# Hybrid network: conv, SSD, attention with delta rule, FFNs, PEER experts

A Trainium2 kernel in raw Bass, and a series of changes to it. Each change is traced through the code, then its result is given.

`build` runs six phases in Python, and each phase appends instructions to one list per engine; the engines replay these lists at the end. `put` gives each counted instruction one increment of its engine's semaphore and returns a token that later instructions name as a wait. `P.dma` returns a token on a slot's semaphore, 16 counts per load, and weights stream on the `sp` queue into a ring of slab buffers. PSUM is cut into eight `Bank` objects, mostly drawn through a `Ring`, and each bank's `free` list holds the tokens that its next writer must wait for. The residual stays in `xT` until `peer`, which transposes it into the memory of `hT`, adds the expert output to it and stores the sum to `out`.

## The inputs

The reference program's inputs, by name, type and shape:

~~~text
x: float32 [1, 512, 1024]
c: float32 [1, 1024]
ada_w: float32 [1024, 12288]
ada_b: float32 [12288]
norm_g: float32 [2, 4, 1024]
a_w_in: float32 [1, 1024, 3072]
a_conv_w: float32 [1, 3, 1024]
a_w_out: float32 [1, 1024, 1024]
m_w_in: float32 [1, 1024, 6176]
m_conv_w: float32 [1, 4, 4096]
m_conv_b: float32 [1, 4096]
m_dt_bias: float32 [1, 32]
m_a_log: float32 [1, 32]
m_d: float32 [1, 32]
m_norm_g: float32 [1, 2048]
m_w_out: float32 [1, 2048, 1024]
f_w_in: float32 [2, 1024, 5632]
f_w_out: float32 [2, 2816, 1024]
c_2: float32 [1, 1024]
w_ada_2: float32 [1, 1024, 6144]
b_ada_2: float32 [1, 6144]
norm1_gain_2: float32 [1, 1024]
w_in_2: float32 [1, 1024, 3592]
attn_q_gain_2: float32 [1, 64]
attn_k_gain_2: float32 [1, 64]
attn_rel_bias_2: float32 [1, 8, 257]
attn_out_gain_2: float32 [1, 512]
dn_conv_w_2: float32 [1, 4, 1536]
dn_a_log_2: float32 [1, 4]
dn_dt_bias_2: float32 [1, 4]
dn_out_gain_2: float32 [1, 128]
w_out_2: float32 [1, 1024, 1024]
norm2_gain_2: float32 [1, 1024]
peer_w_query_2: float32 [1, 1024, 2048]
peer_query_gain_2: float32 [1, 256]
peer_sub_keys_1_2: float32 [1, 128, 128]
peer_sub_keys_2_2: float32 [1, 128, 128]
peer_expert_down_2: float32 [1, 16384, 1024]
peer_expert_up_2: float32 [1, 16384, 1024]
~~~

## The kernel

This version passes the check below. Parts that the changes do not touch are left out, as marked.

~~~python
from contextlib import ExitStack
import concourse.bass as bass
from concourse import mybir
ALU = mybir.AluOpType
ACT = mybir.ActivationFunctionType
F32 = mybir.dt.float32
U32 = mybir.dt.uint32
I32 = mybir.dt.int32
AX_X = mybir.AxisListType.X
D = 1024
S = 512
KD = 8
FF = 2816
KF = 22
EPS = 1e-6
NSLAB = 3
SLAB = 4096
GRING = 12
GG = 4
_COLS = [("c", 8), ("adab", 96), ("ng", 64), ("acw", 24), ("mcw", 128), ("mcb", 32), ("mng", 16),
         ("md", 16), ("c2", 8), ("adab2", 48), ("n1", 8), ("n2", 8), ("aog", 4), ("qg", 1), ("kg", 1),
         ("dcw", 48), ("dog", 1), ("pqg", 2), ("mdt", 1), ("mal", 1), ("dal", 1), ("ddt", 1)]
COL = {}
_at = 0
for _n, _k in _COLS:
    COL[_n] = _at
    _at += _k
NCOL = _at
LEVELS = [1, 2, 4, 8, 16, 32, 64]
CIDENT, CTRI, CTRIS, CBLK, CONES, CGT, CLEV = 0, 1, 2, 3, 4, 5, 6
NCONST = 6 + len(LEVELS)
class Bank:
    def __init__(self, ap, sem=None):
        self.ap = ap
        self.sem = sem
        self.uses = 0
        self.free = []
class Ring:
    def __init__(self, banks):
        self.banks = banks
        self.n = 0
    def next(self):
        b = self.banks[self.n % len(self.banks)]
        self.n += 1
        return b
class Program:
    def __init__(self, nc, ctx):
        self.nc = nc
        self.ctx = ctx
        self.q = {e: [] for e in ("pe", "act", "dve", "pool", "sp")}
        self.sem = {e: ctx.enter_context(nc.semaphore("s_" + e)) for e in ("pe", "act", "dve", "pool")}
        self.n = {e: 0 for e in self.sem}
        self.nsem = 0
        self.stores = []
    def put(self, eng, fn, *waits, quiet=False):
        flat = []
        for w in waits:
            if w is None:
                continue
            flat.extend(w if isinstance(w, list) else [w])
        if quiet:
            self.q[eng].append((fn, flat, None, 0))
            return None
        self.n[eng] += 1
        self.q[eng].append((fn, flat, self.sem[eng], 1))
        return (self.sem[eng], self.n[eng])
    def new_sem(self):
        self.nsem += 1
        return self.ctx.enter_context(self.nc.semaphore(f"d{self.nsem}"))
    def dma(self, eng, out, in_, *waits, slot=None, store=False):
        if slot is None:
            slot = Bank(None, self.new_sem())
        slot.uses += 1
        flat = []
        for w in waits:
            if w is not None:
                flat.extend(w if isinstance(w, list) else [w])
        self.q[eng].append((lambda e: e.dma_start(out, in_), flat, slot.sem, 16))
        tok = (slot.sem, 16 * slot.uses)
        if store:
            self.stores.append(tok)
        return tok
# ... lines 83 to 95 left out
def build(nc, t, out):
    ctx = ExitStack()
    with ctx:
        P = Program(nc, ctx)
        put = P.put
        arena = ctx.enter_context(nc.sbuf_tensor("arena", [128, 53000], F32))
        psum = ctx.enter_context(nc.psum_tensor("psum", [128, 8, 512], F32))
        at = [0]
        def take(n):
            a = at[0]
            at[0] += n
            assert at[0] <= 53000, at[0]
            return arena[:, a:a + n]
# ... lines 109 to 118 left out
        BASE = at[0]
        banks = [Bank(psum[:, i, :]) for i in range(8)]
        ring = Ring(banks)
        def cc(name, i=0, n=1):
            a = COL[name] + i
            return col[:, a:a + n]
# ... lines 125 to 129 left out
        gt_ = const[:, CGT, :]
        def mm(o, pairs, *waits, start=True, stop=True, skip=False):
            n = len(pairs)
            for i, (a, b) in enumerate(pairs):
                def f(e, a=a, b=b, i=i):
                    return e.matmul(o, a, b, start=start and i == 0, stop=stop and i == n - 1,
                                    skip_group_check=skip)
                tok = put("pe", f, *(waits if i == 0 else ()), quiet=i < n - 1)
            return tok
        def tr(o, i_, p, *waits):
            return put("pe", lambda e: e.transpose(o, i_, ident[0:p, 0:p]), *waits)
        def act(o, i_, func, *waits, bias=0.0, scale=1.0, accum=None):
            def f(e):
                k = {} if accum is None else {"accum_out": accum}
                return e.activation(o, i_, func, bias=bias, scale=scale, **k)
            return put("act", f, *waits)
        def tt(o, a, b, op, *waits, eng="dve"):
            return put(eng, lambda e: e.tensor_tensor(o, a, b, op), *waits)
        def ts(o, a, s1, op0, *waits, s2=None, op1=None, eng="dve"):
            def f(e):
                if op1 is None:
                    return e.tensor_scalar(o, a, s1, None, op0)
                return e.tensor_scalar(o, a, s1, s2, op0, op1)
            return put(eng, f, *waits)
        def stt(o, a, s, b, op0, op1, *waits):
            return put("dve", lambda e: e.scalar_tensor_tensor(out=o, in0=a, scalar=s, in1=b, op0=op0, op1=op1),
                       *waits)
        def vmax(o, i_, *waits):
            return put("dve", lambda e: e.max(o, i_), *waits)
        def vindex(o, m, i_, *waits):
            return put("dve", lambda e: e.max_index(o, m, i_), *waits)
        def vdrop(o, m, i_, *waits):
            return put("dve", lambda e: e.match_replace(o, m, i_, -3.0e38), *waits)
        def vcopy(o, i_, *waits):
            return put("dve", lambda e: e.tensor_copy(o, i_), *waits)
        def recip(o, i_, *waits):
            return put("dve", lambda e: e.reciprocal(o, i_), *waits)
        def red(o, i_, op, *waits):
            return put("dve", lambda e: e.tensor_reduce(o, i_, AX_X, op), *waits)
        def slab(src, k=8, w=512):
            b = slabs.next()
            dst = b.ap[:, 0:k * w]
            tok = P.dma("sp", dst, src, b.free, slot=b)
            return b, dst.rearrange("p (k n) -> p k n", k=k), tok
# ... lines 174 to 195 left out
        def mods(n):
            for _ in range(n):
                if pending:
                    mod_slab(pending.pop(0))
        def mods_until(j):
            while pending and pending[0] <= j:
                mod_slab(pending.pop(0))
# ... lines 203 to 218 left out
        def shift(i, k):
            return mod[:, 24 * i + k:24 * i + k + 1]
        def pre(i, k):
            return der[:, 24 * i + k:24 * i + k + 1]
        def post(i, k):
            return der[:, 24 * i + 8 + k:24 * i + 9 + k]
        def sq_stat(bank, src, k, n, mat, *waits):
            b = tmp.next()
            t1 = act(b.ap, src, ACT.Square, b.free, *waits)
            t2 = mm(bank.ap, [(mat, b.ap)], t1, t_const, bank.free if k == 0 else None,
                    start=k == 0, stop=k == n - 1)
            b.free = [t2]
            return t1, t2
        def rstd(bank, tok, n, dst=None, dfree=None):
            if dst is None:
                r = rst.next()
                dst, dfree = r.ap, r.free
            else:
                r = None
            t0 = ts(dst, bank.ap, 1.0 / n, ALU.mult, tok, dfree, s2=EPS, op1=ALU.add)
            bank.free = [t0]
            t1 = act(dst, dst, ACT.Ln, t0)
            t2 = act(dst, dst, ACT.Exp, t1, scale=-0.5)
            return r, dst, t2
        h_free = [[] for _ in range(8)]
        def pre_norm(i, t_sh):
            bank = ring.next()
            for k in range(8):
                _, tok = sq_stat(bank, xT[:, k, :], k, 8, ones, xtok[k])
            r, ra, tr_ = rstd(bank, tok, D)
            toks = []
            for k in range(8):
                t1 = stt(hT[:, k, :], xT[:, k, :], pre(i, k), ra, ALU.mult, ALU.mult, tr_, t_sh, xtok[k], h_free[k])
                t2 = act(hT[:, k, :], hT[:, k, :], ACT.Identity, t1, bias=shift(i, k))
                toks.append(t2)
            r.free = [t1]
            return toks
        def out_proj(src_slabs, rhs, rhs_tok, yT, evac_free, norm=True, half=None, t_post=None):
            stat = banks[7]
            pend = None
            for g in range(2):
                bs = [ring.next() for _ in range(4)]
                for si, (src, k0, nk) in enumerate(src_slabs[g]):
                    b, w, tw = slab(src, nk)
                    last = si == len(src_slabs[g]) - 1
                    for m in range(4):
                        tok = mm(bs[m].ap, [(w[:, k, m * 128:(m + 1) * 128], rhs(k0 + k)) for k in range(nk)],
                                 tw, rhs_tok[k0:k0 + nk], bs[m].free if si == 0 else None,
                                 start=si == 0, stop=last)
                        if last:
                            kk = 4 * g + m
                            if norm:
# ... lines 271 to 276 left out
                                def pend(kk=kk, sb=sb, t2=t2):
                                    t3 = mm(stat.ap, [(ones, sb.ap)], t2, stat.free if kk == 0 else None,
                                            start=kk == 0, stop=kk == 7)
                                    sb.free = [t3]
                                    return t3
                                ytok[kk] = t1
                            else:
                                t1 = stt(xT[:, kk, :], bs[m].ap, post(half, kk), xT[:, kk, :], ALU.mult, ALU.add,
                                         tok, t_post, xtok[kk])
                                bs[m].free = [t1]
                                xtok[kk] = [t1]
                    b.free = [tok]
                mods(1)
            if norm:
                tok = pend()
                r, ra, tr_ = rstd(stat, tok, D)
                for k in range(8):
                    b = tmp.next()
                    t1 = stt(b.ap, yT[:, k, :], post(half, k), ra, ALU.mult, ALU.mult, tr_, t_post, ytok[k], b.free)
                    t2 = tt(xT[:, k, :], xT[:, k, :], b.ap, ALU.add, t1, xtok[k])
                    b.free = [t2]
                    xtok[k] = [t2]
                r.free = [t1]
            return tok
        ytok = [None] * 8
        ring7 = Ring(banks[0:7])
        y_free = [[] for _ in range(8)]
        region_free = []
        def ffn(layer, half):
            nonlocal ring
            at[0] = BASE
            aT = take(KF * 512).rearrange("p (k n) -> p k n", k=KF)
            t_pre, t_post = derived(half)
            ht = pre_norm(half, t_pre)
            atok = [None] * KF
            for j in range(11):
                b, w, tw = slab(t["fin"][layer, j])
                for m in range(2):
                    kk = 2 * j + m
                    bg, bu = ring.next(), ring.next()
                    tg = mm(bg.ap, [(w[:, k, m * 128:(m + 1) * 128], hT[:, k, :]) for k in range(8)],
                            tw, ht, bg.free)
                    tu = mm(bu.ap, [(w[:, k, 256 + m * 128:256 + (m + 1) * 128], hT[:, k, :]) for k in range(8)],
                            bu.free)
                    sb = tmp.next()
                    t1 = act(sb.ap, bg.ap, ACT.Silu, tg, sb.free)
                    bg.free = [t1]
                    t2 = tt(aT[:, kk, :], bu.ap, sb.ap, ALU.mult, tu, t1, region_free)
                    bu.free = [t2]
                    sb.free = [t2]
                    atok[kk] = t2
                b.free = [tu]
                if j % 2 == 1:
                    mods(1)
            for k in range(8):
                h_free[k] = [tu]
            ring_keep = ring
            ring = ring7
            kg = [(0, 8), (8, 8), (16, 6)]
            tok = out_proj([[(t["fout"][layer, g, :, k0 * 512:(k0 + nk) * 512], k0, nk) for k0, nk in kg]
                            for g in range(2)], lambda k: aT[:, k, :], atok, hT, [[tu]] * 8, True, half, t_post)
            ring = ring_keep
            for k in range(8):
                h_free[k] = list(xtok[k])
            region_free[:] = [tok]
        def conv_mixer():
            nonlocal ring
# ... lines 344 to 350 left out
            for j in range(6):
                b, w, tw = slab(t["ain"][j])
                for m in range(4):
# ... lines 354 to 360 left out
                    elif j < 4:
# ... lines 362 to 366 left out
                        for tap, d in ((1, 1), (0, 2)):
                            t1 = stt(uT[:, kk, d:512], vT[:, kk, 0:512 - d], col[:, cw + 8 * tap + kk:cw + 8 * tap + kk + 1],
                                     uT[:, kk, d:512], ALU.mult, ALU.add, t1)
                        ut[kk] = t1
                    else:
# ... lines 372 to 374 left out
                mods(1)
            ring_keep = ring
            ring = ring7
            tok2 = out_proj([[(t["aout"][g], 0, 8)] for g in range(2)], lambda k: uT[:, k, :], ut, hT,
                            [[tok]] * 8, True, 0, t_post)
            ring = ring_keep
            for k in range(8):
                h_free[k] = list(xtok[k])
            region_free[:] = [tok2]
        def conv4(src_bank, dst, wcol, kk, ncol, tok, *waits, bias=None):
            w = lambda tap: col[:, wcol + ncol * tap + kk:wcol + ncol * tap + kk + 1]
            sb = tmp.next()
            if bias is None:
                t1 = act(sb.ap, src_bank.ap, ACT.Copy, tok, sb.free, scale=w(3))
            else:
                t1 = act(sb.ap, src_bank.ap, ACT.Identity, tok, sb.free, scale=w(3), bias=bias)
            for tap, d in ((2, 1), (1, 2), (0, 3)):
                t1 = stt(sb.ap[:, d:512], src_bank.ap[:, 0:512 - d], w(tap), sb.ap[:, d:512], ALU.mult, ALU.add, t1)
            src_bank.free = [t1]
            t2 = act(dst, sb.ap, ACT.Silu, t1, *waits)
            sb.free = [t2]
            return t2
        def softplus(dst, tmp3, *waits):
            e, u, v = tmp3
            t1 = act(e, dst, ACT.Abs, *waits)
            t2 = act(e, e, ACT.Exp, t1, scale=-1.0)
            t3 = ts(u, e, 2.0, ALU.add, t2)
            t4 = recip(u, u, t3)
            t5 = tt(e, e, u, ALU.mult, t4)
            t6 = tt(u, e, e, ALU.mult, t5)
            t7 = ts(v, u, 1.0 / 17.0, ALU.mult, t6)
            for n in (15, 13, 11, 9, 7, 5, 3):
                t7 = stt(v, v, 1.0 / n, u, ALU.add, ALU.mult, t7)
            t8 = stt(v, v, 1.0, e, ALU.add, ALU.mult, t7)
            t9 = ts(v, v, 2.0, ALU.mult, t8)
            return stt(dst, dst, 0.0, v, ALU.max, ALU.add, t9)
        def ssd_mixer():
            nonlocal ring
            at[0] = BASE
            xs = take(16 * 512).rearrange("p (k n) -> p k n", k=16)
            BT = take(8 * 512).rearrange("p (k n) -> p k n", k=8)
            CT = take(8 * 512).rearrange("p (k n) -> p k n", k=8)
            dtT = take(512)[0:32, :]
            daT = take(512)[0:32, :]
            sp3 = [tmp.next() for _ in range(3)]
            dttok = take(128).rearrange("p (c h) -> p c h", c=4)
            datok = take(128).rearrange("p (c h) -> p c h", c=4)
            cstok = take(128).rearrange("p (c h) -> p c h", c=4)
            wtok = take(128).rearrange("p (c h) -> p c h", c=4)
            cdec = take(128).rearrange("p (c h) -> p c h", c=4)
            nega = take(1)
            segb = [Bank(take(512)) for _ in range(2)]
            ceb = [Bank(take(512)) for _ in range(2)]
            cbm = [Bank(take(128)) for _ in range(2)]
# ... lines 429 to 437 left out
            b.free = [tok]
            t1 = act(dtT, bk.ap[0:32, :], ACT.Identity, tok, region_free, bias=cc("mdt")[0:32, :])
            bk.free = [t1]
            ta = act(nega[0:32, :], cc("mal")[0:32, :], ACT.Exp, region_free, t_col)
            ta = ts(nega[0:32, :], nega[0:32, :], -1.0, ALU.mult, ta)
            t2 = softplus(dtT, [s.ap[0:32, :] for s in sp3], t1, *[s.free for s in sp3])
            for s in sp3:
                s.free = [t2]
            t3 = ts(daT, dtT, nega[0:32, 0:1], ALU.mult, t2, ta, region_free)
            bk = ring.next()
            bk2 = ring.next()
            for c in range(4):
                q1 = tr(bk.ap[:, 32 * c:32 * c + 32], dtT[:, 128 * c:128 * c + 128], 32, t2, bk.free, t_const)
                q2 = tr(bk2.ap[:, 32 * c:32 * c + 32], daT[:, 128 * c:128 * c + 128], 32, t3, bk2.free)
            flat = lambda a: a.rearrange("p c h -> p (c h)")
            d1 = act(flat(dttok), bk.ap[:, 0:128], ACT.Copy, q1, region_free)
            d2 = act(flat(datok), bk2.ap[:, 0:128], ACT.Copy, q2, region_free)
            bk.free, bk2.free = [d1], [d2]
            b1, b2 = ring.next(), ring.next()
            q1 = mm(b1.ap[:, 0:128], [(tri, flat(datok))], d2, b1.free)
            q2 = mm(b2.ap[:, 0:128], [(ones, flat(datok))], d2, b2.free)
            q2 = mm(b2.ap[:, 128:256], [(gt_, flat(datok))])
            d3 = act(flat(cstok), b1.ap[:, 0:128], ACT.Copy, q1, region_free)
            d5 = act(flat(cdec), b2.ap[:, 0:128], ACT.Exp, q2, region_free)
            d4 = act(flat(wtok), b2.ap[:, 128:256], ACT.Exp, q2, region_free)
            b1.free, b2.free = [d3], [d4]
            tk = {}
            for j in range(8):
                b, w, tw = slab(t["mxbc"][j])
                for m in range(4):
                    n = 4 * j + m
                    dst, ct = (BT[:, n, :], 16 + n) if n < 8 else (CT[:, n - 8, :], 16 + n) if n < 16 else (xs[:, n - 16, :], n - 16)
                    bk = ring.next()
                    tok = mm(bk.ap, [(w[:, k, m * 128:(m + 1) * 128], hT[:, k, :]) for k in range(8)],
                             tw, ht, bk.free)
                    tk[n] = conv4(bk, dst, COL["mcw"], ct, 32, tok, region_free, bias=cc("mcb", ct))
                b.free = [tok]
                if j % 2:
                    mods(1)
            yb = [[banks[0], banks[1]], [banks[2], banks[3]]]
            rg = Ring(banks[4:8])
            state = {}
            its = [(g, c) for g in range(8) for c in range(4)]
            def stage_a(n):
# ... lines 482 to 484 left out
                s = {}
                b1, b2 = rg.next(), rg.next()
                q1 = mm(b1.ap[:, 0:128], [(BT[:, g, cs], CT[:, g, cs])], tk[g], tk[8 + g], b1.free)
                for r in range(4):
                    q2 = mm(b2.ap[:, 128 * r:128 * r + 128],
                            [(datok[:, c, 4 * g + r:4 * g + r + 1].broadcast_to([128, 128]), tri)], d2, b2.free)
                q3 = tr(b1.ap[:, 128:256], BT[:, g, cs], 128, q1)
                for u in range(2):
                    q4 = tr(b1.ap[:, 256 + 128 * u:384 + 128 * u], xs[:, 2 * g + u, cs], 128, tk[16 + 2 * g + u])
                s["cbm"] = tt(cbm[p].ap, b1.ap[:, 0:128], tri, ALU.mult, q4, cbm[p].free)
                v = segb[p].ap.rearrange("p (r n) -> p r n", r=4)
                hs = slice(4 * g, 4 * g + 4)
                t1 = tt(v, b2.ap.rearrange("p (r n) -> p r n", r=4),
                        cstok[:, c, hs].unsqueeze(2).broadcast_to([128, 4, 128]), ALU.subtract, q2, d3, segb[p].free)
                t2 = ts(segb[p].ap, segb[p].ap, 0.0, ALU.min, t1)
                t3 = act(ceb[p].ap, b2.ap, ACT.Exp, q2, t1, ceb[p].free)
                b2.free = [t1, t3]
                s["e"] = act(segb[p].ap, segb[p].ap, ACT.Exp, t2)
                x4 = xdt[p].ap.rearrange("p (r n) -> p r n", r=4)
                s["xdt"] = tt(x4, b1.ap[:, 256:512].rearrange("p (r n) -> p r n", r=4),
                              dttok[:, c, hs].unsqueeze(2).broadcast_to([128, 4, 64]), ALU.mult, q4, d1, xdt[p].free)
                s["btk"] = act(btk[p].ap, b1.ap[:, 128:256], ACT.Copy, q3, s["xdt"], btk[p].free)
# ... lines 507 to 595 left out
        def hybrid():
# ... lines 597 to 605 left out
            T = take(4096).rearrange("p (h n) -> p h n", h=8)
            Sb = [Bank(take(512)) for _ in range(3)]
            PT = [Bank(take(2048).rearrange("p (j n) -> p j n", j=4)) for _ in range(2)]
            sm = [Bank(take(4)) for _ in range(4)]
            t_T = P.dma("act", T.rearrange("p h n -> p (h n)"), t["relT"], region_free)
            t_T = put("dve", lambda e: e.memset(T[0:64, :, 448:512], -3.0e38), t_T)
            def rows(bk, tok, kk, dst, gain):
                t0 = act(dst, bk.ap, ACT.Copy, tok, region_free)
                bk2 = ring.next()
                sb = tmp.next()
                t1 = act(sb.ap, bk.ap, ACT.Square, sb.free, tok)
                bk.free = [t0, t1]
                t2 = mm(bk2.ap, [(blk, sb.ap)], t1, bk2.free)
                sb.free = [t2]
                r, ra, tr_ = rstd(bk2, t2, 64)
                t3 = stt(dst, dst, gain, ra, ALU.mult, ALU.mult, tr_, t0)
                r.free = [t3]
                return t3
# ... lines 624 to 644 left out
            def att_a(n):
                h, i = its[n]
                L = 128 * (i + 1)
                o = 64 * (h % 2)
                bk = ring.next()
                q = mm(bk.ap[:, 0:L], [(qT[o:o + 64, h // 2, 128 * i:128 * i + 128], kT[o:o + 64, h // 2, 0:L])],
                       qt[h // 2], kt[h // 2], bk.free)
                sb = Sb[n % 3]
                s4 = sm[n % 4]
                t1 = stt(sb.ap[:, 0:L], bk.ap[:, 0:L], 0.125, T[:, h, 512 - L:512], ALU.mult, ALU.add,
                         q, t_T, sb.free)
                bk.free = [t1]
                t2 = red(s4.ap[:, 0:1], sb.ap[:, 0:L], ALU.max, t1, s4.free)
                t2 = ts(s4.ap[:, 1:2], s4.ap[:, 0:1], -1.0, ALU.mult, t2)
                t3 = act(sb.ap[:, 0:L], sb.ap[:, 0:L], ACT.Exp, t2, bias=s4.ap[:, 1:2], accum=s4.ap[:, 2:3])
                state[n] = t3
            def att_b(n):
                h, i = its[n]
                L = 128 * (i + 1)
                sb = Sb[n % 3]
                s4 = sm[n % 4]
                t3 = state.pop(n)
                t4 = recip(s4.ap[:, 3:4], s4.ap[:, 2:3], t3)
                t5 = ts(sb.ap[:, 0:L], sb.ap[:, 0:L], s4.ap[:, 3:4], ALU.mult, t4)
                s4.free = [t5]
                bk = ring.next()
                for j in range(i + 1):
                    q = tr(bk.ap[:, 128 * j:128 * j + 128], sb.ap[:, 128 * j:128 * j + 128], 128, t5, bk.free)
                sb.free = [q]
                pt = PT[h % 2]
                t6 = act(pt.ap[:, 0:i + 1, 128 * i:128 * i + 128], bk.ap[:, 0:L].rearrange("p (j n) -> p j n", n=128),
                         ACT.Copy, q, pt.free if i == 0 else None)
                bk.free = [t6]
                if i == 3:
                    o = 64 * (h % 2)
                    bo = banks[6 + h // 2 % 2]
                    for j in range(4):
                        q = mm(bo.ap[o:o + 64, 128 * j:512], [(vtok[:, j, 64 * h:64 * h + 64], pt.ap[:, j, 128 * j:512])],
                               t6, vt[j], bo.free, start=j == 0, stop=j == 3)
                    pt.free = [q]
                    if h % 2:
                        att_tok[h // 2] = act(mix[:, h // 2, :], bo.ap, ACT.Copy, q)
                        bo.free = [att_tok[h // 2]]
            att_tok = [None] * 4
            for n in range(len(its) + 1):
                if n < len(its):
                    att_a(n)
                if n:
                    att_b(n - 1)
            ring = ring_keep
            bk = ring.next()
            for k in range(4):
                _, tok = sq_stat(bk, mix[:, k, :], k, 4, ones, att_tok[k])
            r, ra, tr_ = rstd(bk, tok, 512)
            mt = [None] * 8
            for k in range(4):
                mt[k] = stt(mix[:, k, :], mix[:, k, :], cc("aog", k), ra, ALU.mult, ALU.mult, tr_, att_tok[k])
            r.free = [mt[3]]
            aft = [mt[3]]
            mods(2)
            at[0] = mark
            Q = take(2048).rearrange("p (k n) -> p k n", k=4)
            K = take(2048).rearrange("p (k n) -> p k n", k=4)
            V = take(2048).rearrange("p (k n) -> p k n", k=4)
            GB = take(2048).rearrange("p (k n) -> p k n", k=4)
            Vtk = take(2048).rearrange("p (c n) -> p c n", c=4)
            Ktk = take(2048).rearrange("p (c n) -> p c n", c=4)
            bT = take(512)[0:4, :]
            gT = take(512)[0:4, :]
            btok = take(16).rearrange("p (c h) -> p c h", c=4)
            gtok = take(16).rearrange("p (c h) -> p c h", c=4)
            eg = take(16).rearrange("p (c h) -> p c h", c=4)
            eb = take(16).rearrange("p (c h) -> p c h", c=4)
            wk = take(16).rearrange("p (c h) -> p c h", c=4)
            gl = take(16).rearrange("p (c h) -> p c h", c=4)
            nega = take(1)
            Lt = Bank(take(512))
            At = [Bank(take(512)) for _ in range(2)]
            Xb = Bank(take(512))
            Db = Bank(take(512))
            DTb = [Bank(take(512)) for _ in range(2)]
            dcy = Bank(take(512))
            Sst = Bank(take(512))
            Rb = Bank(take(512))
            Vn = Bank(take(512))
            v4 = lambda a: a.rearrange("p (h n) -> p h n", h=4)
            fl = lambda a: a.rearrange("p c h -> p (c h)")
            bc = lambda a, n=128: a.unsqueeze(2).broadcast_to([128, 4, n])
            b, w, tw = slab(t["win2ba"], 8, 8)
            bkb, bka = ring.next(), ring.next()
# ... lines 735 to 740 left out
            bka.free = [t1]
            tn = act(nega[0:4, :], cc("dal")[0:4, :], ACT.Exp, aft)
            tn = ts(nega[0:4, :], nega[0:4, :], -1.0, ALU.mult, tn)
            sp3 = [tmp.next() for _ in range(3)]
            t2 = softplus(gT, [s.ap[0:4, :] for s in sp3], t1, *[s.free for s in sp3])
            for s in sp3:
                s.free = [t2]
            t3 = ts(gT, gT, nega[0:4, 0:1], ALU.mult, t2, tn)
            bk = ring.next()
            for c in range(4):
                q = tr(bk.ap[:, 4 * c:4 * c + 4], bT[:, 128 * c:128 * c + 128], 4, t_b, bk.free)
                q = tr(bk.ap[:, 16 + 4 * c:20 + 4 * c], gT[:, 128 * c:128 * c + 128], 4, t3)
            e1 = act(fl(btok), bk.ap[:, 0:16], ACT.Copy, q, aft)
            e2 = act(fl(gtok), bk.ap[:, 16:32], ACT.Copy, q, aft)
# ... lines 755 to 796 left out
            for c in range(4):
                cs = slice(128 * c, 128 * c + 128)
                A_ = At[c % 2]
# ... lines 800 to 828 left out
                DT = DTb[c % 2]
# ... lines 830 to 920 left out
            for m in range(4):
# ... lines 922 to 928 left out
                r, ra, tr_ = rstd(bk2, tq, 128)
                t1 = stt(mix[:, 4 + m, :], mix[:, 4 + m, :], cc("dog"), ra, ALU.mult, ALU.mult, tr_, ot)
                r.free = [t1]
                mt[4 + m] = tt(mix[:, 4 + m, :], mix[:, 4 + m, :], sb.ap, ALU.mult, t1, tz)
# ... lines 933 to 936 left out
            for k in range(8):
                h_free[k] = [tok]
            region_free[:] = list(xtok[7])
        def peer():
            nonlocal ring
# ... lines 942 to 947 left out
            for j in range(4):
                b, w, tw = slab(t["pq"][j])
                for m in range(4):
                    kk = 4 * j + m
                    bk = ring.next()
                    tok = mm(bk.ap, [(w[:, k, m * 128:(m + 1) * 128], hT[:, k, :]) for k in range(8)], tw, ht, bk.free)
                    qt[kk] = act(qry[:, kk, :], bk.ap, ACT.Copy, tok, region_free)
                    if m % 2 == 0:
                        bk2 = ring.next()
                    _, tq = sq_stat(bk2, bk.ap, m % 2, 2, ones, tok)
                    bk.free = [qt[kk], (P.sem["act"], P.n["act"])]
                    if m % 2:
                        r, ra, tr_ = rstd(bk2, tq, 256)
                        for u in (1, 0):
                            i = kk - u
                            qt[i] = stt(qry[:, i, :], qry[:, i, :], cc("pqg", 1 - u), ra, ALU.mult, ALU.mult, tr_, qt[i])
                        r.free = [qt[kk]]
                b.free = [tok]
            done = [tok]
            slab_free = [x for s in slabs.banks for x in s.free]
            keys = slabs.banks[0].ap[:, 0:256].rearrange("p (a n) -> p a n", a=2)
            tkeys = P.dma("sp", slabs.banks[0].ap[:, 0:256], t["keys"], slabs.banks[0].free, slot=slabs.banks[0])
            tiota = P.dma("sp", slabs.banks[0].ap[:, 256:272], t["iota"], slabs.banks[0].free)
            iota = slabs.banks[0].ap[:, 256:272]
            o = 272
            base0 = slabs.banks[0].ap
            gB = base0[:, 512:1536]
            Sc = base0[:, 1536:3584].rearrange("p (a n) -> p a n", a=16)
            small = base0[:, 3584:4096]
            htk = slabs.banks[1].ap.rearrange("p (c n) -> p c n", c=4)
            cand = slabs.banks[2].ap[:, 0:2048].rearrange("p (h n) -> p h n", h=8)
            eq = slabs.banks[2].ap[:, 2048:4096]
            f1, f2 = slabs.banks[1].free, slabs.banks[2].free
            tht = [None] * 4
            for c in range(4):
                for k in range(8):
                    if k % 4 == 0:
                        bk = ring.next()
                    q = tr(bk.ap[:, 128 * (k % 4):128 * (k % 4) + 128], hT[:, k, 128 * c:128 * c + 128], 128, ht[k], bk.free)
                    if k % 4 == 3:
                        tht[c] = act(htk[:, c, 512 * (k // 4):512 * (k // 4) + 512], bk.ap, ACT.Copy, q, f1)
                        bk.free = [tht[c]]
            hfree = [q]
            for k in range(8):
# ... lines 992 to 995 left out
                if k % 4 == 3:
                    tgB = act(gB[:, 512 * (k // 4):512 * (k // 4) + 512], bk.ap, ACT.Copy, q, slabs.banks[0].free)
                    bk.free = [tgB]
            xtk = hT.rearrange("p k n -> p (k n)").rearrange("p (c n) -> p c n", c=4)
            txt = [None] * 4
            for c in range(4):
                for k in range(8):
                    if k % 4 == 0:
                        bk = ring.next()
                    q = tr(bk.ap[:, 128 * (k % 4):128 * (k % 4) + 128], xT[:, k, 128 * c:128 * c + 128], 128, xtok[k], bk.free)
                    if k % 4 == 3:
                        txt[c] = act(xtk[:, c, 512 * (k // 4):512 * (k // 4) + 512], bk.ap, ACT.Copy, q, hfree, done)
# ... lines 1008 to 1018 left out
            NG = len(gslots)
            sm_at = [0]
            def smt(n, src=small):
                a = sm_at[0]
                sm_at[0] += n
                assert sm_at[0] <= 512
                return src[:, a:a + n]
# ... lines 1026 to 1028 left out
            def bg(n):
                a = bat[0]
                bat[0] += n
                assert bat[0] <= 1900
                return big[:, a:a + n]
# ... lines 1034 to 1127 left out
            for c in range(4):
# ... lines 1129 to 1131 left out
                for grp in range(128 // GG):
                    sl = []
                    for i in range(GG):
# ... lines 1135 to 1145 left out
                        t1 = put("dve", lambda e, gs=gs, i=i, dt_=dt_, c=c: e.tensor_tensor_reduce(
                            gs.ap[:, 0:1024], gs.ap[:, 0:1024], htk[:, c, :], 1.0, 0.0, ALU.mult, ALU.add,
                            dt_.ap[:, i:i + 1]), tg, tht[c], dt_.free if i == 0 else None)
                        sl.append((gs, tg, t1))
                    dt_ = dots[grp % 4]
                    t2 = act(dt_.ap, dt_.ap, ACT.Gelu, t1)
                    t3 = tt(dt_.ap, dt_.ap, gates[c % 2][:, grp * GG:grp * GG + GG], ALU.mult, t2, tgate)
                    for i in range(GG):
                        s_i = grp * GG + i
                        gs, tg, t1 = sl[i]
                        dg = diag[(grp * GG + i) % 8]
                        t4 = act(dg.ap, ident, ACT.Copy, t3, dg.free, scale=dt_.ap[:, i:i + 1])
                        for u in range(2):
                            q = mm(acc[u].ap, [(dg.ap, gs.ap[:, 1024 + 512 * u:1536 + 512 * u])], t4, tg,
                                   acc[u].free if s_i == 0 else None, start=s_i == 0, stop=s_i == 127)
                        dg.free = [q]
                        gs.free = [q, t1]
                    dt_.free = [t4]
                    next(nxt, None)
                    next(nxt, None)
                idx_free[c % 2] = [gs.free[0]]
                gate_free[c % 2] = [t3]
                for _ in nxt:
                    pass
                for u in range(2):
                    f = gfin[2 * (c % 2) + u]
                    us = slice(512 * u, 512 * u + 512)
                    t5 = tt(f.ap, acc[u].ap, gB[:, us], ALU.mult, q, tgB, f.free)
                    acc[u].free = [t5]
                    t6 = tt(f.ap, f.ap, xtk[:, c, us], ALU.add, t5, txt[c])
                    tk = P.dma("sp", out[0, 128 * c:128 * c + 128, us], f.ap, t6, store=True)
                    f.free = [tk]
        phases = [conv_mixer, lambda: ffn(0, 1), ssd_mixer, lambda: ffn(1, 3), hybrid, peer]
        for ph in phases:
            ph()
        block = ctx.enter_context(nc.Block())
        @block.sync
        def _(e):
            P.replay("sp", e)
            for s, v in P.stores:
                e.wait_ge(s, v)
        @block.gpsimd
        def _(e):
            P.replay("pool", e)
        @block.scalar
        def _(e):
            P.replay("act", e)
        @block.tensor
        def _(e):
            P.replay("pe", e)
        @block.vector
        def _(e):
            P.replay("dve", e)
def _layout(inputs):
    import numpy as np
    g = {k: np.asarray(v) for k, v in inputs.items()}
    def slabs(w, width=512):
        k, n = w.shape
        return np.ascontiguousarray(
            w.reshape(k // 128, 128, n // width, width).transpose(2, 1, 0, 3).reshape(n // width, 128, -1))
    def colv(v):
        return v.reshape(-1, 128).T
    a = {}
    a["xT"] = np.ascontiguousarray(g["x"][0].reshape(S, 8, 128).transpose(2, 1, 0).reshape(128, -1))
    a["ada"] = slabs(g["ada_w"])
    a["ada2"] = slabs(g["w_ada_2"][0])
    w = g["a_w_in"][0]
    a["ain"] = slabs(np.concatenate([w[:, 1024:2048], w[:, 2048:3072], w[:, 0:1024]], axis=1))
    a["aout"] = slabs(g["a_w_out"][0])
    w = g["m_w_in"][0]
    a["mdt"] = slabs(w[:, 6144:6176], 32)[0]
    a["mxbc"] = slabs(np.concatenate([w[:, 4096:5120], w[:, 5120:6144], w[:, 2048:4096]], axis=1))
    a["mz"] = slabs(w[:, 0:2048])
    a["mout"] = slabs(g["m_w_out"][0])
    fi = []
    fo = []
# ... lines 1222 to 1241 left out
    def place(name, v):
        v = v if v.ndim == 2 else v[:, None]
        col[:v.shape[0], COL[name]:COL[name] + v.shape[1]] = v
# ... lines 1245 to 1257 left out
    place("qg", np.tile(g["attn_q_gain_2"][0], 2))
    place("kg", np.tile(g["attn_k_gain_2"][0], 2))
# ... lines 1260 to 1274 left out
def kernel(**inputs):
# ... lines 1276 to 1281 left out
    aps = {k: nc.dram_tensor("in_" + k, arrays["in_" + k].shape, _mybir.dt.float32, kind="ExternalInput").ap()
           for k in (n[3:] for n in arrays)}
    out = nc.dram_tensor("out", (1, S, D), _mybir.dt.float32, kind="ExternalOutput").ap()
# ... lines 1285 to 1288 left out
~~~

## The check

Each version is built for the chip and then run in the instruction-level simulator with its race detector on. The run must end, and the outputs must be finite and agree with the reference within bounds. A version can fail by a data race (a PSUM bank conflict among them), a semaphore race, a deadlock, NaN or inf, wrong values, a read of memory that it has not written, or a refusal by the build. The simulator fills memory that was never written with NaN and refuses most reads of bytes that still belong to an earlier tile.

## Change 1, to the kernel above

This one passes the check and is taken as given; some later changes start from it.

~~~diff
--- before.py
+++ after.py
@@ -17,6 +17,7 @@
 SLAB = 4096
 GRING = 12
 GG = 4
+STOP = 99
 _COLS = [("c", 8), ("adab", 96), ("ng", 64), ("acw", 24), ("mcw", 128), ("mcb", 32), ("mng", 16),
          ("md", 16), ("c2", 8), ("adab2", 48), ("n1", 8), ("n2", 8), ("aog", 4), ("qg", 1), ("kg", 1),
          ("dcw", 48), ("dog", 1), ("pqg", 2), ("mdt", 1), ("mal", 1), ("dal", 1), ("ddt", 1)]
@@ -301,6 +302,10 @@
         ytok = [None] * 8
         ring7 = Ring(banks[0:7])
         y_free = [[] for _ in range(8)]
+        def finish_early():
+            tk = P.dma("sp", out.rearrange("a (k n) d -> k (a n d)", k=128),
+                       xT.rearrange("p k n -> p (k n)"), [x for l in xtok for x in l], store=True)
+            return tk
         region_free = []
         def ffn(layer, half):
             nonlocal ring
@@ -1176,8 +1181,12 @@
                     tk = P.dma("sp", out[0, 128 * c:128 * c + 128, us], f.ap, t6, store=True)
                     f.free = [tk]
         phases = [conv_mixer, lambda: ffn(0, 1), ssd_mixer, lambda: ffn(1, 3), hybrid, peer]
-        for ph in phases:
+        for i, ph in enumerate(phases):
+            if i >= STOP:
+                break
             ph()
+        if STOP < len(phases):
+            finish_early()
         block = ctx.enter_context(nc.Block())
         @block.sync
         def _(e):
~~~

## Change 2, to the kernel above

~~~diff
--- before.py
+++ after.py
@@ -456,11 +456,11 @@
             b1, b2 = ring.next(), ring.next()
             q1 = mm(b1.ap[:, 0:128], [(tri, flat(datok))], d2, b1.free)
             q2 = mm(b2.ap[:, 0:128], [(ones, flat(datok))], d2, b2.free)
-            q2 = mm(b2.ap[:, 128:256], [(gt_, flat(datok))])
             d3 = act(flat(cstok), b1.ap[:, 0:128], ACT.Copy, q1, region_free)
-            d5 = act(flat(cdec), b2.ap[:, 0:128], ACT.Exp, q2, region_free)
-            d4 = act(flat(wtok), b2.ap[:, 128:256], ACT.Exp, q2, region_free)
-            b1.free, b2.free = [d3], [d4]
+            d4 = tt(flat(wtok), b2.ap[:, 0:128], flat(cstok), ALU.subtract, q2, d3, region_free)
+            d5 = act(flat(cdec), b2.ap[:, 0:128], ACT.Exp, q2, d4, region_free)
+            d4 = act(flat(wtok), flat(wtok), ACT.Exp, d4)
+            b1.free, b2.free = [d3], [d4, d5]
             tk = {}
             for j in range(8):
                 b, w, tw = slab(t["mxbc"][j])
~~~

The change drops the `gt_` matmul and forms `wtok` as the exponential of the chunk total in `b2` minus `cstok`. Two things are to be checked: whether the total minus `cstok` equals the sum that `gt_` gave, within the bounds, and whether the VectorE and ScalarE reads of `b2` are ordered against each other and both covered by `b2.free`.

The matmul with `tri` puts the sum of `datok[k]` over `tri[k, m]` into row m of `cstok`. `stage_a` multiplies the B-by-C products by the same `tri` as its causal mask, so `tri[k, m]` is 1 for k up to m. The `ones` matmul gives the sum over all 128 tokens in every row of `b2`, and `gt_`, going by its name, summed k above m. Total minus inclusive sum is that same remainder. The terms are fp32: at a total near 1000 the spacing is about 6e-5, which moves the exponential by that fraction. The values stay within the bounds.

The VectorE `tt` waits for `q2`, the one matmul into `b2`, and for `d3`, which wrote `cstok`. `d5` waits for that `tt`, so ScalarE and VectorE never read the bank together, which the Trainium skill's page "PSUM — Partial Sum Buffer" forbids. The in-place `Exp` waits for the same token and rebinds `d4`. `b2.free = [d4, d5]` therefore covers both reads, and the remaining name `d4` marks the last write of `wtok`.

Verdict: it passes the check.

Result: the version passed the check.

## Change 3, on top of change 1

~~~diff
--- before.py
+++ after.py
@@ -972,7 +972,7 @@
             slab_free = [x for s in slabs.banks for x in s.free]
             keys = slabs.banks[0].ap[:, 0:256].rearrange("p (a n) -> p a n", a=2)
             tkeys = P.dma("sp", slabs.banks[0].ap[:, 0:256], t["keys"], slabs.banks[0].free, slot=slabs.banks[0])
-            tiota = P.dma("sp", slabs.banks[0].ap[:, 256:272], t["iota"], slabs.banks[0].free)
+            tiota = P.dma("sp", slabs.banks[0].ap[:, 256:272], t["iota"], slot=slabs.banks[0])
             iota = slabs.banks[0].ap[:, 256:272]
             o = 272
             base0 = slabs.banks[0].ap
~~~

The change makes the `iota` load count on the semaphore of `slabs.banks[0]`, which the `keys` load also uses, and drops its wait on `slabs.banks[0].free`. Two things are to be checked: whether every wait on `tkeys` or `tiota` passes only once the data it names has landed, and whether the write of columns 256:272 still follows every earlier access to that slab.

With a `slot`, `P.dma` raises `slot.uses` and returns `(slot.sem, 16 * slot.uses)`. If the `keys` load is use n of `slabs.banks[0]`, `tkeys` stands for 16n and `tiota` for 16(n+1) on one semaphore. The `iota` load has no wait and follows directly on `sp`, so both can be in flight. The Trainium skill's page "DMA: Bandwidth & Descriptors" says that each of a load's engines adds its own increment when its share lands; 128 partitions use 16 engines.

Let the count stand at 16(n-1). Fifteen engines finish `keys`, and one of them also finishes `iota`: the count is 16n while eight partitions of `keys` are missing. A wait on `tkeys` can be met by either load and does not show that columns 0:256 have landed. `tiota` needs all 32 increments and is exact.

The `keys` load ahead on `sp` waits for `slabs.banks[0].free`, and the sequencer serves that wait before dispatch. The `iota` load is issued after it, into other columns, so its write follows the earlier accesses. The shared semaphore alone is a race.

Verdict: it fails with a semaphore race.

Result: the version failed with a semaphore race.

~~~text
SemaphoreRace: PE (I-11385) waits for semaphore $104 d1 >= 608, which can be met by SP (I-268) (incremented it to 608) and also by SP (I-269) (incremented it to 624): on hardware the wait may pass after either.
~~~

## Change 4, on top of change 1

~~~diff
--- before.py
+++ after.py
@@ -403,16 +403,16 @@
             e, u, v = tmp3
             t1 = act(e, dst, ACT.Abs, *waits)
             t2 = act(e, e, ACT.Exp, t1, scale=-1.0)
-            t3 = ts(u, e, 2.0, ALU.add, t2)
-            t4 = recip(u, u, t3)
-            t5 = tt(e, e, u, ALU.mult, t4)
-            t6 = tt(u, e, e, ALU.mult, t5)
-            t7 = ts(v, u, 1.0 / 17.0, ALU.mult, t6)
-            for n in (15, 13, 11, 9, 7, 5, 3):
-                t7 = stt(v, v, 1.0 / n, u, ALU.add, ALU.mult, t7)
-            t8 = stt(v, v, 1.0, e, ALU.add, ALU.mult, t7)
-            t9 = ts(v, v, 2.0, ALU.mult, t8)
-            return stt(dst, dst, 0.0, v, ALU.max, ALU.add, t9)
+            t3 = ts(u, e, 1.0, ALU.add, t2)
+            t4 = act(v, u, ACT.Ln, t3)
+            t5 = ts(u, u, 1.0, ALU.subtract, t4, s2=1e-30, op1=ALU.max)
+            t6 = recip(u, u, t5)
+            t7 = tt(v, v, e, ALU.mult, t4, t6)
+            t8 = tt(v, v, u, ALU.mult, t7)
+            t9 = tt(u, e, e, ALU.mult, t8)
+            t10 = tt(u, e, u, ALU.subtract, t9)
+            t11 = tt(v, v, u, ALU.max, t10)
+            return stt(dst, dst, 0.0, v, ALU.max, ALU.add, t11)
         def ssd_mixer():
             nonlocal ring
             at[0] = BASE
@@ -972,7 +972,7 @@
             slab_free = [x for s in slabs.banks for x in s.free]
             keys = slabs.banks[0].ap[:, 0:256].rearrange("p (a n) -> p a n", a=2)
             tkeys = P.dma("sp", slabs.banks[0].ap[:, 0:256], t["keys"], slabs.banks[0].free, slot=slabs.banks[0])
-            tiota = P.dma("sp", slabs.banks[0].ap[:, 256:272], t["iota"], slabs.banks[0].free)
+            tiota = P.dma("sp", slabs.banks[0].ap[:, 256:272], t["iota"], slot=slabs.banks[0])
             iota = slabs.banks[0].ap[:, 256:272]
             o = 272
             base0 = slabs.banks[0].ap
~~~

The change rewrites `softplus` around an `Ln` of `1 + e` with a correction, and moves the `iota` load onto the semaphore of `slabs.banks[0]` without its own wait. Two things are to be checked: whether the new `softplus` is finite and accurate for every `e` from 0 to 1, and whether each wait on `tkeys` or `tiota` passes only after its data has landed.

Once `e` is below 2^-24, `t3 = ts(u, e, 1.0, ALU.add, t2)` rounds `u` to 1.0. The next lines turn `u - 1` into 1e-30 and its reciprocal into 1e30, so `v` is the `Ln` of 1.0 times `e` times 1e30. The `ALU.max` with `e - e*e` bounds `v` only from below. The Trainium skill's page "ScalarE: Activation LUTs" says that table results are not fp32-exact and that the measured error of `exp` is largest at segment edges; 1.0 is the edge of a binade. If `Ln` left a residue of 1e-9 there, `e` = 1e-8 would make `v` 1e13, so accuracy is not secured for every `e`. That would be a fault of values, compared only after the run ends.

Both loads now name `slot=slabs.banks[0]`, so `tkeys` is 16n and `tiota` 16(n+1) on one semaphore. The `iota` load has no wait and can be in flight beside `keys`. Each of 16 engines adds one increment per load. Fourteen engines done with `keys`, two of them also with `iota`, bring the count to 16n with two shares of `keys` missing. Either load can satisfy a wait on `tkeys`; `tiota` needs all 32 increments. The race is met during the run, before any value is compared.

Verdict: it fails with a semaphore race.

Result: the version failed with a semaphore race.

~~~text
SemaphoreRace: PE (I-11389) waits for semaphore $104 d1 >= 608, which can be met by SP (I-268) (incremented it to 608) and also by SP (I-269) (incremented it to 624): on hardware the wait may pass after either.
~~~
